# A change to a kernel

A Trainium2 kernel in raw Bass. Each change is traced through the code before it is run; then its result is given, and at the end why.

## The inputs

From the reference program:

~~~python
D_MODEL = 1024
BATCH = 1
SEQ = 512
DEPTH = 2
GRID_W = 64
CTX_LEN = 256
HEAD_DIM = 64
NA_HEADS = 8
NA_WIN_H = 8
NA_WIN_W = 16
GQA_Q_HEADS = 8
GQA_KV_HEADS = 2
GQA_REP = GQA_Q_HEADS // GQA_KV_HEADS
NA_WIDTH = NA_HEADS * HEAD_DIM
GQA_Q_WIDTH = GQA_Q_HEADS * HEAD_DIM
GQA_KV_WIDTH = GQA_KV_HEADS * HEAD_DIM
IN_SIZES = (NA_WIDTH, NA_WIDTH, NA_WIDTH, GQA_Q_WIDTH, GQA_KV_WIDTH, GQA_KV_WIDTH, D_MODEL, D_MODEL)
IN_COLS = sum(IN_SIZES)
IN_SPLITS = tuple(int(v) for v in np.cumsum(IN_SIZES)[:-1])
D_FF = -(-(8 * D_MODEL) // (3 * 256)) * 256
Q_BLOCK = 128
ROPE_THETA = 10000.0
EPS = 1e-6
SCALE = HEAD_DIM ** -0.5
DEPTH_2 = 1
CHUNK = 64
PLE_DIM = 256
D_MIX = D_MODEL
D_CONV = D_MIX // 2
D_LRU = D_MIX - D_CONV
CONV_HEADS = 8
LRU_HEADS = 8
LRU_HEAD_DIM = D_LRU // LRU_HEADS
CONV_WIDTH = 31
LRU_CONV_WIDTH = 4
LRU_C = 8.0
N_GROUPS = 4
EXPERTS_PER_GROUP = 8
N_EXPERTS = N_GROUPS * EXPERTS_PER_GROUP
TOP_K = 2
D_EXPERT = D_MODEL // 2
ROUTE_BLOCK = 128
def setup_inputs(seed=0):
    out = dict(first_inputs(seed))
    for name, value in second_inputs(seed + 1).items():
        if name != "x":
            out[name + "_2"] = value
    return out
def setup_inputs(seed=0):
    import zlib
    import numpy as np
    out = dict(_drawn_inputs(seed))
    spreads = {}
    factors = {'norm1': 4.526,
     'na_rpb': 4.149,
     'q_gain': 8.0,
     'k_gain': 8.0,
     'conv_dw_b_2': 2.967,
     'conv_ln_b_2': 3.854,
     'lru_b_r_2': 8.0,
     'lru_b_i_2': 13.361,
     'b_group_2': 4.986,
     'b_expert_2': 5.378,
     'g_ple_2': 7.754,
     'g_ple_proj_2': 2.884}
    for name, (base, spread) in spreads.items():
        noise = np.random.default_rng([zlib.crc32(name.encode()), seed]).standard_normal(out[name].shape)
        drawn = base * np.exp(spread * noise) if base else spread * noise
        out[name] = __import__('jax').numpy.asarray(drawn.astype(out[name].dtype))
    for name, factor in factors.items():
        out[name] = (out[name] * factor).astype(out[name].dtype)
    return out
~~~

## The kernel

This version passes the check below. Parts that the changes do not touch are left out, as marked.

~~~python
import concourse.bass as bass
from concourse import mybir
from contextlib import ExitStack
import numpy as np
P = 128
D = 1024
KD = D // P
NL, NC = 512, 256
T = NL + NC
LAYERS = 2
FF = 2816
KF = FF // P
# ... lines 13 to 16 left out
RING = 2
SLOT = KD * 256
KH = KF // 2
FFQ = (6, KH - 6)
# ... lines 21 to 26 left out
EVACUATION = {"mod_head": "-", "mod_rest": "-", "merge": "AAVVAAVV", "w_o": "V", "ffn_in0": "AV", "ffn_in1": "AV",
              "ffn_out0": "--VV", "ffn_out1": "--VV", "w_in2": "A", "w_out2": "V"}
DIRECT = ("mod_head", "mod_rest")
SLOT0 = {}
# ... lines 31 to 33 left out
for _l in range(LAYERS + 1):
    for _name, _count in layer_slots(_l) if _l < LAYERS else [("w_in2", 8), ("w_out2", 4)]:
        SLOT0[_l, _name] = len(CHUNKS)
# ... lines 37 to 54 left out
def splits(s):
    return sum(SPLIT[:s + 1])
# ... lines 57 to 80 left out
EVICTS = {"na": "AV", "ctx": "V", "gqa": "VAV"}
# ... lines 82 to 102 left out
def build(nc, stream, vecs, consts, xT, ctxT, bias, experts, router, router_b, lru_w, w_ple, pT, w_gate, out):
# ... lines 104 to 110 left out
    with es:
# ... lines 112 to 117 left out
        X = sb("X", [P, KD, T])
# ... lines 119 to 124 left out
        ring = at("ring", 0, RING * SLOT).rearrange("p (r n) -> p r n", n=SLOT)
        h_parts = at("h_parts", 4096, 2 * KD * T, f32r)
        B = at("first_block", B0, 26112)
        BR = at("half_slots", B0 + 22016, 4 * D, f32r)
# ... lines 129 to 142 left out
        tokens_up = at("tokens_up", 14336 + 24576, 3 * D, f32r)
# ... lines 144 to 158 left out
        fg = sb("final_and_mix_gain", [P, KD])
# ... lines 160 to 162 left out
        def view(t, at, *shape):
            n = int(np.prod(shape))
            ap = t[:, at:at + n]
            return ap.rearrange("p (a b) -> p a b", b=shape[-1]) if len(shape) == 2 else ap
        HS = [view(h_parts, i * KD * T, KD, T) for i in range(2)]
        SR = [view(BR, i * 2 * D, 2, D) for i in range(2)]
        KU = view(BR, 256, 5, T)
        KL = [view(kn_low, 0, 4, T)[:, t, :] for t in range(4)] + [kg_low[:, :]]
        KNA, Y = view(B, 0, 4, T), view(B, 3072, 8, T)
        QNA, QG = view(B, 3072, 4, T), view(B, 6144, 4, T)
        KG = view(B, 9216, 1, T)
        V = view(B, 9984, 6, 640)
        RAWH, SQH, NGH, CGH = (view(B, 13824 + i * 1536, 2, T) for i in range(4))
        PBN, PTN = view(B, 13824, 3, 512), view(B, 15360, 2, 1024)
        VS, BIAS = view(B, 17408, 3, 512), view(B, 19200, 4, 768)
        PTG, PBG = view(B, 13824, 2, 2 * T), view(B, 19200, 3, T)
# ... lines 179 to 181 left out
        RAW, SQ, CG = view(B, 0, 2, T), view(B, 1536, 2, T), view(B, 3072, 2, T)
        NG = SQ
        TM = view(B, 4608, 4, T)
# ... lines 185 to 192 left out
        H2 = [view(h2_parts, i * KD * NL, KD, NL) for i in range(2)]
        MIX = [view(mix_up, 0, KD, NL), view(mix_low, 0, KD, NL)]
        ps = [es.enter_context(nc.psum_tensor(f"ps{i}", [P, 1024], fp32)) for i in range(4)]
# ... lines 196 to 206 left out
        loaded = [sem(f"slot{r}_loaded") for r in range(RING)]
        steps = sem("steps_done")
# ... lines 209 to 221 left out
        hi_done = sem("upper_parts_ready")
        lo_done = sem("both_parts_ready")
# ... lines 224 to 276 left out
        WP = view(scr, 5120, 2, D)
# ... lines 278 to 286 left out
        def token_part(x, c, q):
            if x == 0 and c < 3:
                return tokens_up[:, c * D + q * 4 * P:c * D + (q + 1) * 4 * P].rearrange("p (a b) -> p a b", a=2)
# ... lines 290 to 293 left out
            at = (c - 2) * D + q * 4 * P
# ... lines 295 to 335 left out
            return (PBN if ALL_PAIRS[u // 2][1][0] else PBG)[:, u % 3, :]
        def p_turned(g):
            return (PTN if ALL_PAIRS[g][1][0] else PTG)[:, g % 2, :]
        def score_cols(g):
            pair = ALL_PAIRS[g][1]
            at = 512 * (g % 2) if kind(pair) != "gqa" else 0
            return slice(at, at + width(pair))
        def scores_free(g):
            near = [kind(ALL_PAIRS[x][1]) for x in (g, g - 1) if x >= 0]
            return 2 * g if "gqa" in near else 2 * g - 2
        def bias_rows(h, qb):
            at = 19200 + 768 * (h % 4) + 256 * (0, 1, 1, 2)[qb]
            return B[:, 18944:2 * at - 18944].rearrange("p (two n) -> p two n", two=2)[:, :, 0:256]
        def in_grid(ap):
            return ap.rearrange("p (r b c) -> p b r c", r=8, b=8)
        def in_blocks(ap):
            return ap.rearrange("p (b r c) -> p b r c", b=8, r=8)
        def updating_step(n, m):
            if n % 2:
                return 2 * SLOT0[n // 2, "w_o"] + m
            return 2 * SLOT0[n // 2 - 1, "ffn_out1"] + 4 * (m // 2) + 2 + m % 2
        def raw_half(s):
# ... lines 358 to 365 stand in the diff
            if isinstance(i, int):
                return evacuated(who, s + per * i)
            return (evacuated(who, s + per) - evacuated(who, s)) * i + evacuated(who, s)
        @block.sync
        def _(sp):
            def load(n, i=0):
                m = n - RING
                if m >= 0 and SPLIT[2 * m]:
                    sp.wait_ge(lo_done, 8 * i + splits(2 * m + 1))
                elif m >= 0:
                    sp.wait_ge(steps, 8 * i + (2 * m + 2))
                k = CHUNKS[n]
                sp.dma_start(ring[:, n % RING, 0:k * 256],
                             stream[ds(4 * i + n, 1), :, 0:k * 256].rearrange("a p n -> p (a n)"))\
                  .then_inc(loaded[n % RING], 16)
            def load_phase(n0, count):
                for n in range(n0, n0 + min(count, 4)):
                    load(n)
                rounds = count // 4 - 1
                if rounds > 0:
                    with sp.Fori(1, 1 + rounds) as i:
# ... lines 387 to 390 left out
            def load_at(n, i):
                m = n + 4 - RING
                if SPLIT[2 * m]:
                    sp.wait_ge(lo_done, 8 * i + (splits(2 * m + 1) - 8))
                else:
                    sp.wait_ge(steps, 8 * i + (2 * m - 6))
                k = CHUNKS[n]
                sp.dma_start(ring[:, n % RING, 0:k * 256],
                             stream[ds(4 * i + n, 1), :, 0:k * 256].rearrange("a p n -> p (a n)"))\
                  .then_inc(loaded[n % RING], 16)
# ... lines 401 to 403 left out
            load_phase(SLOT0[2, "w_in2"], 8)
            load_phase(SLOT0[2, "w_out2"], 4)
            sp.wait_ge(steps, 2 * N_STREAM)
# ... lines 407 to 420 left out
            for k in range(KD):
                sp.wait_ge(x_upd, 9 + k)
                sp.dma_start(out[k * P:(k + 1) * P, :], X[:, k, 0:NL]).then_inc(xo, 16)
            sp.wait_ge(xo, 16 * KD)
        @block.tensor
        def _(pe):
            def wait_slot(n, extra=0):
                pe.wait_ge(loaded[n % RING], 16 * (n // RING + 1) + extra)
            def wait_half(s, extra=0):
                u = previous_user(s)
                if u:
                    pe.wait_ge(evac[u[0]], u[1] + extra)
            def half_free(s, per=0, i=0):
                if isinstance(i, int):
                    wait_half(s + per * i)
                else:
                    who, count = previous_user(s + per)
                    inc = evacuated(who, s + per) - evacuated(who, s)
                    pe.wait_ge(evac[who], inc * i + (count - inc))
            def product(s, parts, nt, per=0, i=0, tile=0, start=True, stop=True, ready=None):
                pe.wait_ge(lo_done, per * i + splits(s))
                last_k = CHUNKS[s // 2] - 1
                for k in range(last_k + 1):
                    if ready:
                        ready(k)
                    for a, b in pieces(nt):
                        for n, (x, y) in enumerate(((0, 0), (0, 1), (1, 0))):
# ... lines 448 to 459 stand in the diff
            kept = []
            def mod_turn():
                tile, l = kept[-1]
                pe.wait_ge(mod_kept, len(kept))
                for half in range(2):
                    c = 768 + 96 * l + 2 * (tile + half)
                    last = nc.tensor.matmul(ps[3][:, c:c + 2], mrow[:, half * P:(half + 1) * P], fold, start=True, stop=True)
                last.then_inc(mod_turned, 1)
            def mod_slot(n, tile, l, first=False):
                if not first:
                    mod_turn()
                wait_slot(n)
                w = ring[:, n % RING, :].rearrange("p (k n) -> p k n", n=256)
                for k in range(KD):
                    g = 32 * (k % 4)
                    last = nc.tensor.matmul(ps[3][g:g + 32, 512:768], sc2[:, k, :], w[:, k, :], start=k < 4, stop=k >= 4)
                last.then_inc(steps, 2)
                kept.append((tile, l))
            def spread_sum(n, nt):
                pe.wait_ge(summed, 7 * n + 7)
                pe.wait_ge(squared, 8 * n + 8)
# ... lines 481 to 494 left out
            for l in range(LAYERS):
# ... lines 496 to 531 left out
                for j in range(18):
                    s = s0 + j
                    wait_half(s)
                    product(s, HS, ntq if j < 4 or 10 <= j < 14 else T, ready=h_tile(2 * l) if j == 0 else None)
# ... lines 536 to 545 left out
                NP = len(pairs)
# ... lines 547 to 625 left out
                for i in range(NP + 2):
                    ready = range(len(EVICTS[kind(pairs[i - 1])])) if 1 <= i <= NP else []
                    wide = i < NP and kind(pairs[i]) == "gqa"
                    if wide:
                        turn(i - 1, ready[:1])
                    if i < NP:
                        scores(i)
                    if not wide:
                        turn(i - 1, ready[:1])
# ... lines 635 to 640 left out
                    turn(i - 1, ready[1:])
# ... lines 642 to 644 left out
                def merge_round(i):
                    for j in range(4):
                        for half in range(2):
                            s = s0 + 2 * j + half
                            half_free(s, 8, i)
                            if j % 2 == 0:
                                product(s, HS, nt, 8, i)
                            else:
                                tile = 0 if j == 1 else 4
                                first = isinstance(i, int) and half == 0
                                product(s, YS2, nt, 8, i, tile,
                                        ready=(lambda k: pe.wait_ge(y_lo, 16 * l + tile + k + 1)) if first else None)
# ... lines 657 to 660 left out
                for j in range(8):
                    wait_half(s0 + j)
                    product(s0 + j, MS2, nt, ready=(lambda k: pe.wait_ge(y_lo, 16 * l + 9 + k)) if j == 0 else None)
                spread_sum(2 * l + 1, nt)
                for hf in range(2):
                    s0 = 2 * SLOT0[l, f"ffn_in{hf}"]
                    def ffn_in_slots(j0, j1, i=0):
                        for j in range(2 * j0, 2 * j1):
                            half_free(s0 + j, 4, i)
                            product(s0 + j, HS, nt, 4, i, ready=h_tile(2 * l + 1) if hf == 0 and j == 0 else None)
# ... lines 671 to 675 left out
                    def ffn_out_round(i):
                        for j in range(4):
# ... lines 678 to 680 left out
                            product(s0 + j, GS, nt, 4, i, FFQ[0] * (j // 2), start=j < 2, stop=j >= 2,
                                    ready=(lambda k: pe.wait_ge(gs_lo, done + FFQ[0] * (j // 2) + k + 1)) if first else None)
# ... lines 683 to 697 left out
            def first_tiles(k):
# ... lines 699 to 701 left out
            def before_last(k):
# ... lines 703 to 715 left out
            def convolve(n):
                t = PE_CONV[n]
                pe.wait_ge(scaled, SCALED["u", t])
                for d in range(TAPS):
                    c = n * TAPS + d
                    pe.wait_ge(diag, c + 1)
                    nc.tensor.matmul(ps[n][:, NL:2 * NL], DG[c], UC[:, t, d:d + NL], start=d == 0,
                                     stop=d == TAPS - 1).then_inc(conv_p, 1)
            def conv_mean():
                pe.wait_ge(gact, 8)
                pe.wait_ge(conv_k, 3)
                pe.wait_ge(conv_kp, 1)
                for t in range(4):
                    last = nc.tensor.matmul(ps[2][:, 0:NL], onesm, CV[:, t, :], start=t == 0, stop=t == 3)
                last.then_inc(lnm, 1)
            def conv_variance():
                for t in range(4):
                    pe.wait_ge(lns, t + 1)
                    last = nc.tensor.matmul(ps[3][:, 0:NL], onesm, TH[:, t, :], start=t == 0, stop=t == 3)
                last.then_inc(lnm, 1)
            s0 = 2 * SLOT0[2, "w_in2"]
# ... lines 737 to 746 stand in the diff
                    conv_mean()
                if j == 12:
                    conv_variance()
            s0 = 2 * SLOT0[2, "w_out2"]
            for j in range(8):
                s = s0 + j
                wait_half(s)
                product(s, MIX, NL, ready=(lambda k: pe.wait_ge((mix_loc, mix_lo)[k // 4], k % 4 + 1)) if j == 0 else None)
            spread_sum(4, NL)
            pe.wait_ge(r_in, 32)
            pe.wait_ge(h2, 8)
            for c in range(4):
                for k in range(KD):
                    last = nc.tensor.matmul(ps[3][:, c * 64:c * 64 + NR], H[:, k, c * P:(c + 1) * P], WR[:, k, :],
                                            start=k == 0, stop=k == KD - 1)
            last.then_inc(rl, 1)
            for c in range(3):
                if c < 2:
                    wait_half(2 * N_STREAM + c)
                for k in range(KD):
                    last = nc.tensor.transpose(ps[c][:, k * P:(k + 1) * P], H[:, k, c * P:(c + 1) * P], ident)
# ... lines 768 to 807 left out
            with pe.Fori(0, total) as i:
# ... lines 809 to 831 left out
                for kk in range(2):
                    q = 8 + 2 * kk
                    pe.wait_ge(m_load[q // 2], 32 * i + 32)
                    for k in range(2):
                        for n in range(2):
                            for x in range(2):
                                w = MR[:, q + x, k * D + 512 * n:k * D + 512 * n + 512]
# ... lines 839 to 886 left out
        def _(act):
            act.dma_start(vec[:, :], vecs).then_inc(inputs, 16)
            act.dma_start(cst[:, :], consts).then_inc(inputs, 16)
            for k in range(KD):
                act.dma_start(X[:, k, 0:NL], xT[k * P:(k + 1) * P, :]).then_inc(x_loaded, 16)
                act.dma_start(X[:, k, NL:T], ctxT[k * P:(k + 1) * P, :]).then_inc(x_loaded, 16)
# ... lines 893 to 896 left out
            def keep_mod(n):
                act.wait_ge(steps, 2 * n + 2)
                act.activation(mrow[:, :], ps[3][:, 512:768], ACT.Copy).then_inc(mod_kept, 1)
            def squares(n, nt, tiles=range(KD)):
                for m in tiles:
# ... lines 902 to 911 left out
                    act.activation(CGS[n][:, m % 2, 0:nt], X[:, m, 0:nt], ACT.Square).then_inc(squared, 1)
# ... lines 913 to 915 left out
            def upper_h(l, which, nt):
                n = 2 * l + which
                for k in range(KD):
# ... lines 919 to 925 left out
                    if k % 2:
                        last.then_inc(h_sum, 1)
                        act.wait_ge(h_sum, 4 * n + k // 2 + 1)
                        last = act.activation(HS[0][:, k, 0:nt], TM[:, k % 4, 0:nt], ACT.Copy)
                    last.then_inc(h_hi, 1)
            def upper(s, per=0, i=0):
                if not is_split(s):
                    return
                act.wait_ge(loaded[(s // 2) % RING], 4 * per * i + 16 * (s // 4 + 1))
                act.wait_ge(steps, per * i + (s - 1))
                act.activation(part(0, s), raw_half(s), ACT.Copy).then_inc(hi_done, 1)
            def gained(m):
                act.wait_ge(evac["V"], evacuated("V", updating_step(4, m)))
                act.wait_ge(small_q, LAYERS + 1)
                act.activation(H2[0][:, m, :], X[:, m, 0:NL], ACT.Copy, scale=fg[:, m:m + 1]).then_inc(y2_hi, 1)
                if m >= 2:
                    act.wait_ge(both_sums, 2 * m - 2)
                act.activation(SQP[:, m % 2, :], X[:, m, 0:NL], ACT.Square).then_inc(both_sq, 1)
                act.activation(SQP[:, 2 + m % 2, :], X[:, m, 0:NL], ACT.Square, scale=vcol("final_norm", m))\
# ... lines 945 to 947 left out
            for l in range(LAYERS):
                ntq = T if l == 0 else NL
                if l == 0:
                    upper(2 * SLOT0[0, "gq"])
                    upper(2 * SLOT0[0, "gq"] + 1)
                root(2 * l, T)
                upper_h(l, 0, T)
                def step_done(s):
                    upper(s + 2)
                    act.wait_ge(steps, s + 1)
                def keep_head(t):
# ... lines 959 to 964 left out
                    act.activation(RAWH[:, t % 2, 0:nt], ps[s % 2][:, 0:nt], ACT.Copy).then_inc(evac["A"], 1)
# ... lines 966 to 972 left out
                def keep_v_features(j, s):
# ... lines 974 to 980 left out
                    act.activation(RAWH[:, (j + 1) % 2, 0:T], ps[s % 2][:, 0:T], ACT.Copy).then_inc(evac["A"], 1)
                def keep_v(j):
# ... lines 983 to 985 left out
                    last = act.activation(V[:, :, at:at + P], ps[2][:, 0:T].rearrange("p (c n) -> p c n", n=P), ACT.Copy)
                    if j:
                        last = act.activation(VS[:, :, at:at + P], ps[3][:, 0:3 * P].rearrange("p (c n) -> p c n", n=P),
                                              ACT.Copy)
# ... lines 990 to 997 left out
                for j in range(4):
                    step_done(s + j)
                    act.activation(KNA[:, j, :], ps[(s + j) % 2][:, 0:T], ACT.Copy).then_inc(evac["A"], 1)
# ... lines 1001 to 1003 left out
                for j in range(4):
                    step_done(s + j)
                    act.activation(QNA[:, j, 0:ntq], ps[(s + j) % 2][:, 0:ntq], ACT.Copy, scale=QSCALE)\
# ... lines 1007 to 1014 left out
                NP = len(pairs)
                g0 = G0[l]
                slot = SLOT0[l, "mod_rest"]
                def upper_k(t):
                    src = KNA[:, t, :] if t < 4 else KG[:, 0, :]
                    act.activation(KU[:, t, :], src, ACT.Copy).then_inc(k_hi, 1)
                def keep_turned(i, groups):
                    for n in groups:
                        j = GROUP0[g0 + i] + n
                        if GROUP_BY[j] == "A":
                            act.wait_ge(s_tr, j + 1)
                            act.activation(p_turned(g0 + i)[:, 512 * n:512 * n + 512],
                                           ps[2][:, 512 * (j % 2):512 * (j % 2) + 512], ACT.Copy).then_inc(s_pt["A"], 1)
                def soften(i, half):
# ... lines 1029 to 1035 left out
                    act.activation(p_rows(u)[:, 0:width(pairs[i])], ps[half][:, score_cols(g)], ACT.Exp,
                                   bias=small[:, 0, u % 8:u % 8 + 1], scale=-1.0 if kind(pairs[i]) == "na" else 1.0,
                                   accum_out=small[:, 1, u % 8:u % 8 + 1]).then_inc(s_exp, 1)
                act.wait_ge(g_q, 5 * (l + 1))
                act.wait_ge(steps, 2 * SLOT0[l, "mod_rest"])
                upper_k(0)
                for i in range(NP + 2):
                    ready = range(len(EVICTS[kind(pairs[i - 1])])) if 1 <= i <= NP else []
                    wide = i < NP and kind(pairs[i]) == "gqa"
                    if not wide:
                        keep_turned(i - 1, ready[:1])
# ... lines 1047 to 1049 left out
                    keep_turned(i - 1, ready if wide else ready[1:])
                    if i >= 2:
# ... lines 1052 to 1055 left out
                        act.activation(yn[:, :, :], ps[3][:, 2 * P * (g % 2):2 * P * (g % 2) + 2 * P], ACT.Copy)\
# ... lines 1057 to 1064 left out
                upper(s0)
                upper(s0 + 1)
                act.wait_ge(s_y, g0 + NP)
                for k in range(KD):
                    act.activation(YS2[0][:, k, 0:nt], Y[:, k, 0:nt], ACT.Copy).then_inc(y_hi, 1)
                def gates(i):
                    for j in range(4):
                        for half in range(2):
                            s = s0 + 2 * j + half
                            upper(s + 2, 8, i)
                            if j % 2:
                                continue
                            act.wait_ge(steps, 8 * i + (s + 1))
# ... lines 1078 to 1085 left out
                act.wait_ge(steps, 2 * SLOT0[l, "w_o"])
                for k in range(KD):
                    act.wait_ge(merged, 8 * l + k + 1)
                    act.activation(MS2[0][:, k, 0:nt], M[:, k, 0:nt], ACT.Copy).then_inc(y_hi, 1)
                for m in range(KD):
                    upper(2 * SLOT0[l, "w_o"] + m + 2)
# ... lines 1092 to 1094 left out
                for hf in range(2):
                    s0 = 2 * SLOT0[l, f"ffn_in{hf}"]
                    done = (2 * l + hf) * KH
                    def hidden(j0, j1, i=0):
                        for j in range(j0, j1):
                            s = s0 + 2 * j
                            upper(s + 2, 4, i)
                            act.wait_ge(steps, 4 * i + (s + 1))
                            if j >= 2:
                                act.wait_ge(gs_lo, 2 * i + (done + j - 1))
                            act.activation(RAW[:, j % 2, 0:nt], ps[0][:, 0:nt], ACT.Silu).then_inc(evac["A"], 1)
                            upper(s + 3, 4, i)
                            act.wait_ge(evac["V"], ev("V", s + 1, 4, i))
                            if isinstance(i, int):
                                dst, src = GS[0][:, j, 0:nt], RAW[:, j % 2, 0:nt]
                            else:
                                dst, src = GS[0][:, ds(2 * i + j, 1), 0:nt], RAW[:, j % 2:j % 2 + 1, 0:nt]
                            act.activation(dst, src, ACT.Copy).then_inc(gs_hi, 1)
                    hidden(0, 3)
                    with act.Fori(0, (KH - 3) // 2) as i:
                        hidden(3, 5, i)
                    s0 = 2 * SLOT0[l, f"ffn_out{hf}"]
                    if hf == 0:
                        for j in range(16):
                            upper(s0 + j + 2)
                    else:
                        for j in range(16):
                            upper(s0 + j + 2)
                            if j % 4 >= 2 and l == 0:
                                squares(2, T, [2 * (j // 4) + j % 2])
                            elif j % 4 >= 2:
                                gained(2 * (j // 4) + j % 2)
# ... lines 1127 to 1146 stand in the diff
                    act.wait_ge(scaled, SCALED[{"g": "u", "v": "u", "x": "x", "l": "l"}[kind], t])
                act.activation(RW[:, i % 4, :], ps[s % 2][:, 0:NL], ACT.Copy).then_inc(evac["A"], 1)
            def conv_gate(i):
                act.wait_ge(scaled, SCALED[MIX_HALVES[i]])
                act.activation(RW[:, i % 4, :], RW[:, i % 4, :], ACT.Sigmoid).then_inc(sig_ok, 1)
            def lru_gelu(t):
                act.wait_ge(scaled, SCALED["l", t])
                act.activation(in_grid(GL[:, t, :]), in_blocks(RW[:, (12 + t) % 4, :]), ACT.Gelu_apprx_tanh).then_inc(gl_ok, 1)
            def diagonal(c):
                t, d = PE_CONV[c // TAPS], c % TAPS
                act.activation(DG[c], ident, ACT.Copy, scale=vcol("conv_w", 4 * d + t)).then_inc(diag, 1)
            def first_taps(t):
                act.wait_ge(scaled, SCALED["u", t])
                act.activation(CV[:, t, :], UC[:, t, 0:NL], ACT.Identity, scale=vcol("conv_w", t), bias=vcol("conv_b", t))\
                   .then_inc(tap_a, 1)
                if t == 2:
                    act.wait_ge(conv_k, 1)
                act.activation(CVB[t % 2], UC[:, t, 1:1 + NL], ACT.Copy, scale=vcol("conv_w", 4 + t)).then_inc(tap_a, 1)
            def first_short_taps():
                for t in range(4):
                    act.wait_ge(scaled, SCALED["x", t])
                    act.activation(XR[:, t, :], XL[:, t, 0:NL], ACT.Identity, scale=vcol("lru_w", t), bias=vcol("lru_b", t))\
# ... lines 1169 to 1176 left out
            act.activation(RS, ps[2][:, 0:NL], ACT.Copy).then_inc(rs_kept, 1)
            act.activation(RS1, ps[2][:, NL:2 * NL], ACT.Copy).then_inc(rs_kept, 1)
# ... lines 1179 to 1202 left out
            for t in range(4):
                act.wait_ge(gact, 2 * t + 1)
                act.activation(TH[:, t, :], LA[:, t, :], ACT.Tanh, scale=lam8[:, 6, t:t + 1]).then_inc(lth, 1)
            for t in range(4):
                act.wait_ge(lth, t + 1)
                act.activation(LA[:, t, :], LA[:, t, :], ACT.Exp, scale=lam8[:, 7, t:t + 1]).then_inc(lexp, 1)
# ... lines 1209 to 1220 left out
            act.activation(LNR, ps[3][:, 0:NL], ACT.Sqrt, bias=epsc[:, 0:1], scale=2.0).then_inc(lnr, 1)
            raw(13)
            for t in range(4):
                act.wait_ge(lnn, t + 1)
                act.activation(CV[:, t, :], CV[:, t, :], ACT.Silu, scale=vcol("ln_g", t), bias=vcol("ln_b", t))\
                   .then_inc(yconv, 1)
                act.wait_ge(yconv, t + 1)
                act.activation(in_blocks(MIX[0][:, t, :]), in_grid(CV[:, t, :]), ACT.Copy).then_inc(mix_hi, 1)
            def lru_upper(t):
                act.wait_ge(ylru, t + 1)
                act.activation(in_blocks(MIX[0][:, 4 + t, :]), in_grid(LH[:, t, :]), ACT.Copy).then_inc(mix_hi, 1)
# ... lines 1232 to 1241 left out
            for m in range(KD):
                upper(2 * SLOT0[2, "w_out2"] + m + 2)
                squares(4, NL, [m])
            root(4, NL)
            for c in range(4):
# ... lines 1247 to 1251 left out
                for q in range(2):
                    act.activation(token_part(0, c, q), ps[c % 3][:, 512 * q:512 * q + 512].rearrange("p (a b) -> p a b", a=2),
                                   ACT.Copy).then_inc(htk_a, 1)
            act.wait_ge(r_ok, 1)
            total = act.value_load(total_i[0:1, 0:1], min_val=PAIRS, max_val=PAIRS * (NL // CAP))
            def gathered(half, n):
                act.wait_ge(m_xg, 2 * n + (half - 1))
                act.activation(XT[:, half, :], ps[0][:, 512 * half:512 * half + 512], ACT.Copy).then_inc(m_xt, 1)
            def keep_tokens(n):
                act.wait_ge(m_tt, 2 * n)
                act.activation(scr[:, 512:1024], ps[0][:, 512:1024], ACT.Copy).then_inc(m_xga, 1)
            def slot_weights(n):
                act.wait_ge(m_selt, n)
                act.activation(SELT, ps[3][:, 0:512], ACT.Copy, accum_out=wslot[:, 0:1]).then_inc(m_w, 1)
# ... lines 1266 to 1269 left out
            with act.Fori(0, total) as i:
# ... lines 1271 to 1274 left out
                act.activation(scr[:, 3072:3584], ps[3][:, 512:1024], ACT.Copy).then_inc(m_gk, 1)
                act.wait_ge(m_w, i + 1)
                act.wait_ge(m_steps, 12 * i + 12)
                act.activation(YP[0], ps[2][:, :].rearrange("p (a b) -> p a b", a=2), ACT.Copy, scale=wslot[:, 0:1])\
# ... lines 1279 to 1285 left out
            for m in range(KD):
                squares(5, NL, [m])
                act.wait_ge(e_pe, m + 1)
                act.activation(EB[:, m, :], ps[m % 2][:, 0:NL], ACT.Copy).then_inc(e_k, 1)
# ... lines 1290 to 1303 left out
        def _(pool):
# ... lines 1305 to 1316 left out
            def lower(s, per=0, i=0):
                if not is_split(s):
                    return
                pool.wait_ge(hi_done, per * i + splits(s))
                nc.gpsimd.tensor_tensor(part(1, s), raw_half(s), part(0, s).bitcast(fp32), ALU.subtract)\
                    .then_inc(lo_done, 1)
            def lower_h(n, nt):
                for k in range(1, KD, 2):
                    pool.wait_ge(h_hi, 8 * n + k + 1)
                    nc.gpsimd.tensor_tensor(HS[1][:, k, 0:nt], TM[:, k % 4, 0:nt], HS[0][:, k, 0:nt].bitcast(fp32),
                                            ALU.subtract).then_inc(h_lop, 1)
# ... lines 1328 to 1341 left out
            for l in range(LAYERS):
# ... lines 1343 to 1348 left out
                for j in range(18):
# ... lines 1350 to 1352 left out
                    if j == 8:
                        pool.wait_ge(g_q, 5 * (l + 1))
                        nc.gpsimd.memset(B[:, 18944:19200], 0.0).then_inc(no_bias, 1)
# ... lines 1356 to 1358 left out
                NP = len(pairs)
                g0 = G0[l]
                def query_parts(i):
# ... lines 1362 to 1368 left out
                    nc.gpsimd.tensor_tensor(q_parts[:, 2 + g % 2, :], src, q_parts[:, g % 2, :].bitcast(fp32),
                                            ALU.subtract).then_inc(q_lo, 1)
# ... lines 1371 to 1373 left out
                pool.wait_ge(steps, 2 * SLOT0[l, "mod_rest"])
# ... lines 1375 to 1405 left out
                    s0 = 2 * SLOT0[l, f"ffn_out{hf}"]
                    if hf == 0:
                        for j in range(16):
                            lower(s0 + j + 2)
                    else:
                        for j in range(16):
                            if j < 14:
                                lower(s0 + j + 2)
                            if j % 4 >= 2 and l == 0:
                                sum_squares(2, T, [2 * (j // 4) + j % 2])
                            if j >= 14:
                                lower(s0 + j + 2)
            s0 = 2 * SLOT0[2, "w_in2"]
            pool.wait_ge(steps, s0)
            nc.gpsimd.memset(WB, 0.0).then_inc(wb_zero, 1)
            pool.wait_ge(wb_zero, 1)
            for j in range(2):
                lower(s0 + j + 2)
            for j in range(8):
                lo = (j % 2) * HD
                for g in range(2):
                    pool.dma_start(WB[lo:lo + HD, g, j // 2, lo:lo + HD], lru_w[g, j]).then_inc(wb_in, 16)
            pool.dma_start(WR[:, :, :].rearrange("p k n -> p (k n)"), router).then_inc(r_in, 16)
            pool.dma_start(rb[:, :], router_b).then_inc(r_in, 16)
            for j in range(16, 18):
                lower(s0 + j)
            for m in range(KD):
                sum_squares(4, NL, [m])
                lower(2 * SLOT0[2, "w_out2"] + m + 2)
            for n in (5, 6):
                sum_squares(n, NL)
        @block.vector
        def _(dve):
            def rstd(n, nt):
                dve.wait_ge(rooted, n + 1)
                nc.vector.reciprocal(rms[:, 0:nt // P], rms[:, 0:nt // P]).then_inc(rstd_ok, 1)
                dve.wait_ge(rstd_ok, 2 * n + 1)
                c = nt // P
                nc.vector.tensor_tensor(NGS[n][:, 1, 0:nt].rearrange("p (c n) -> p c n", n=P),
                                        ident[:, None, :].to_broadcast([P, c, P]),
                                        rms[:, 0:c, None].to_broadcast([P, c, P]), ALU.mult).then_inc(rstd_ok, 1)
                dve.wait_ge(spread, n + 1)
            def times_rstd(n, nt):
                l, which = n // 2, n % 2
                rstd(n, nt)
                dve.wait_ge(mod_ready, n + 1)
                def kinds():
                    return [(kind, a, b) for kind, (a, b) in enumerate(((0, NL), (NL, nt))) if a < b]
                def lower_h(k):
                    dve.wait_ge(h_hi, 8 * n + k + 1)
                    for kind, a, b in kinds():
                        last = nc.vector.scalar_tensor_tensor(out=HS[1][:, k, a:b], in0=TM[:, k % 4, a:b],
                                                              scalar=mod[:, 48 * l + 24 * which + k, kind:kind + 1],
                                                              in1=HS[0][:, k, a:b].bitcast(fp32), op0=ALU.add,
                                                              op1=ALU.subtract)
                    last.then_inc(h_lov, 1)
                for k in range(KD):
                    if k >= 4:
                        dve.wait_ge((h_lov, h_lop)[k % 2], 4 * n + (k - 4) // 2 + 1)
                    for kind, a, b in kinds():
                        last = nc.vector.scalar_tensor_tensor(out=TM[:, k % 4, a:b], in0=X[:, k, a:b],
# ... lines 1467 to 1488 left out
            def mod_gain(l, which):
                for kind in range(2):
                    a = 48 * l + 24 * which + 8
                    ins = nc.vector.scalar_tensor_tensor(out=amod[:, 2 * l + which, :, kind], in0=mod[:, a:a + 8, kind],
                                                         scalar=1.0, in1=vcol(f"norm{which + 1}{l}", 0, 8),
                                                         op0=ALU.add, op1=ALU.mult)
                    ins.then_inc(mod_ready, 1) if kind else None
            dve.wait_ge(inputs, 32)
            nc.vector.tensor_tensor(fg[:, :], vcol("final_norm", 0, KD), vcol("g_mix", 0, KD), ALU.mult).then_inc(small_q, 1)
            for l in range(LAYERS):
                nc.vector.tensor_scalar(qg8[:, l:l + 1], vcol(f"q_gain{l}"), QSCALE, None, ALU.mult).then_inc(small_q, 1)
            for n in range(8):
                dve.wait_ge(steps, 2 * n + 2)
# ... lines 1502 to 1505 left out
            for l in range(LAYERS):
# ... lines 1507 to 1535 left out
                NP = len(pairs)
                g0 = G0[l]
                def lower_k(t):
                    dve.wait_ge(k_hi, 5 * l + t + 1)
                    nc.vector.tensor_tensor(KL[t], KNA[:, t, :] if t < 4 else KG[:, 0, :], KU[:, t, :].bitcast(fp32),
                                            ALU.subtract).then_inc(k_lo, 1)
# ... lines 1542 to 1548 left out
                def largest(i, half):
# ... lines 1550 to 1556 left out
                    if kind(pairs[i]) == "na":
# ... lines 1558 to 1561 left out
                        nc.vector.tensor_tensor_reduce(out=xs, in0=xs, in1=bias_rows(h, qb), scale=-1.0, scalar=3e38,
                                                       op0=ALU.add, op1=ALU.min, accum_out=top).then_inc(s_mx, 1)
                    else:
                        nc.vector.tensor_reduce(top, x, AX.X, ALU.max, negate=True).then_inc(s_mx, 1)
                lower_k(0)
                for i in range(NP + 2):
                    ready = range(len(EVICTS[kind(pairs[i - 1])])) if 1 <= i <= NP else []
                    wide = i < NP and kind(pairs[i]) == "gqa"
                    if wide:
                        keep_turned(i - 1, ready[:1])
# ... lines 1572 to 1574 left out
                    keep_turned(i - 1, ready[1:] if wide else ready)
# ... lines 1576 to 1590 left out
                def lower_y(parts, src, first):
                    for k in range(KD):
                        dve.wait_ge(y_hi, first + k + 1)
                        nc.vector.tensor_tensor(parts[1][:, k, 0:nt], src[:, k, 0:nt], parts[0][:, k, 0:nt].bitcast(fp32),
                                                ALU.subtract).then_inc(y_lo, 1)
                lower_y(YS2, Y, 16 * l)
                def products(i):
                    for j in (1, 3):
                        for half in range(2):
                            s = s0 + 2 * j + half
                            dve.wait_ge(steps, 8 * i + (s + 1))
# ... lines 1602 to 1616 left out
                def update(s, g0, m):
                    dve.wait_ge(steps, s + 1)
                    for kind, (a, b) in enumerate(((0, NL), (NL, nt))):
# ... lines 1620 to 1622 left out
                        last = nc.vector.scalar_tensor_tensor(out=X[:, m, a:b], in0=ps[s % 2][:, a:b], scalar=gate,
                                                              in1=X[:, m, a:b], op0=ALU.mult, op1=ALU.add)
# ... lines 1625 to 1628 left out
                for hf in range(2):
                    s0 = 2 * SLOT0[l, f"ffn_in{hf}"]
                    done = (2 * l + hf) * KH
                    def hidden(j0, j1, i=0):
                        for j in range(j0, j1):
                            s = s0 + 2 * j + 1
                            dve.wait_ge(steps, 4 * i + (s + 1))
# ... lines 1636 to 1644 left out
                            nc.vector.tensor_tensor(dst, g, hi.bitcast(fp32), ALU.subtract).then_inc(gs_lo, 1)
# ... lines 1646 to 1649 left out
                    for j in range(4):
                        for half in range(2):
                            update(s0 + 4 * j + 2 + half, 40, 2 * j + half)
                            if l == 1 and hf == 1:
                                m = 2 * j + half
                                dve.wait_ge(y2_hi, m + 1)
                                nc.vector.scalar_tensor_tensor(out=H2[1][:, m, :], in0=X[:, m, 0:NL], scalar=fg[:, m:m + 1],
                                                               in1=H2[0][:, m, :].bitcast(fp32), op0=ALU.mult,
                                                               op1=ALU.subtract).then_inc(y2_lo, 1)
# ... lines 1659 to 1663 left out
            def link(ins):
                links[0] += 1
                ins.then_inc(chain, 1)
                dve.wait_ge(chain, links[0])
            def plain_norm(n, name):
                rstd(n, NL)
                for k in range(KD):
                    nc.vector.scalar_tensor_tensor(out=H[:, k, 0:NL], in0=X[:, k, 0:NL], scalar=vcol(name, k),
# ... lines 1672 to 1706 left out
                for d in range(first, last):
                    src, w = UC[:, t, d:d + NL], vcol("conv_w", 4 * d + t)
                    dst = (CV[:, t, :], CVB[t % 2])[d % 2]
                    if d < 4:
                        dve.wait_ge(tap_a, (1, 3, 9)[t] + d % 2)
                    else:
                        dve.wait_ge(conv_t, taps[0] - 1)
                    nc.vector.scalar_tensor_tensor(out=dst, in0=src, scalar=w, in1=dst, op0=ALU.mult, op1=ALU.add)\
                        .then_inc(conv_t, 1)
                    taps[0] += 1
                if last == TAPS:
                    dve.wait_ge(conv_t, taps[0])
                    nc.vector.tensor_tensor(CV[:, t, :], CV[:, t, :], CVB[t % 2], ALU.add).then_inc(conv_k, 1)
                    kept[0] += 1
            def short_convolution():
                for e in range(1, LTAPS):
                    for t in range(4):
                        if e == 1:
                            dve.wait_ge(tap_a, 4 + t + 1)
                        else:
                            dve.wait_ge(xr_t, 4 * (e - 2) + t + 1)
# ... lines 1728 to 1734 stand in the diff
                half = RW[:, i % 4, :]
                if i == 4:
                    nc.vector.memset(XL[:, :, 0:LTAPS - 1], 0.0)
                if kind in "gl":
                    nc.vector.tensor_tensor(half, half, RS, ALU.mult).then_inc(scaled, 1)
                elif kind == "x":
                    nc.vector.tensor_tensor(in_grid(XL[:, t, LTAPS - 1:LTAPS - 1 + NL]), in_blocks(half), in_blocks(RS),
                                            ALU.mult).then_inc(scaled, 1)
                else:
                    gate_half = RW[:, (i - 1) % 4, :]
                    dve.wait_ge(sig_ok, (1, 2, 4, 3)[t])
                    nc.vector.tensor_tensor(gate_half, gate_half, RS, ALU.mult).then_inc(scaled, 1)
                    dve.wait_ge(scaled, SCALED["s", t])
                    nc.vector.tensor_tensor(in_grid(UC[:, t, TAPS - 1:TAPS - 1 + NL]), in_blocks(half), in_blocks(gate_half),
                                            ALU.mult).then_inc(scaled, 1)
            scale_half(0)
            scale_half(1)
            convolve(0, 2, 10)
            scale_half(2)
            scale_half(3)
            convolve(0, 10, 17)
# ... lines 1756 to 1794 left out
            for t in range(4):
                dve.wait_ge(mix_hi, t + 1)
                nc.vector.tensor_tensor(in_blocks(MIX[1][:, t, :]), in_grid(CV[:, t, :]),
                                        in_blocks(MIX[0][:, t, :].bitcast(fp32)), ALU.subtract).then_inc(mix_loc, 1)
# ... lines 1799 to 1808 left out
            for t in range(4):
                dve.wait_ge(mix_hi, 4 + t + 1)
                nc.vector.tensor_tensor(in_blocks(MIX[1][:, 4 + t, :]), in_grid(LH[:, t, :]),
                                        in_blocks(MIX[0][:, 4 + t, :].bitcast(fp32)), ALU.subtract).then_inc(mix_lo, 1)
            dve.wait_ge(steps, 2 * SLOT0[2, "w_out2"])
            for m in range(KD):
                nc.vector.scalar_tensor_tensor(out=X[:, m, 0:NL], in0=X[:, m, 0:NL], scalar=vcol("final_norm", m), in1=RS1,
                                               op0=ALU.mult, op1=ALU.mult).then_inc(xr_ok, 1)
            for m in range(KD):
                s = 2 * SLOT0[2, "w_out2"] + m
                dve.wait_ge(steps, s + 1)
                dve.wait_ge(xr_ok, m + 1)
                nc.vector.tensor_tensor(X[:, m, 0:NL], ps[s % 2][:, 0:NL], X[:, m, 0:NL], ALU.add).then_inc(evac["V"], 1)
# ... lines 1822 to 1833 left out
            def hottest(hot, vals, eq, cand, top, best, n):
                link(nc.vector.tensor_reduce(top, vals, AX.X, ALU.max))
                link(nc.vector.tensor_tensor(eq, vals, over(top, n), ALU.is_equal))
                idx = eidx[:, 0:n][:, None, :].to_broadcast([P, 4, n])
                link(nc.vector.scalar_tensor_tensor(out=cand, in0=eq, scalar=100.0, in1=idx, op0=ALU.mult,
                                                    op1=ALU.subtract))
                link(nc.vector.tensor_reduce(best, cand, AX.X, ALU.max))
# ... lines 1841 to 1847 left out
            nc.vector.tensor_tensor(GSH, g4, over(gmax, NG4), ALU.subtract).then_inc(re1, 1)
# ... lines 1849 to 1857 left out
            nc.vector.tensor_tensor(dif, m2, m1, ALU.subtract).then_inc(re1, 1)
            def lower_tokens(c):
                for q in range(2):
# ... lines 1861 to 1864 left out
                    if n == 2:
                        nc.vector.tensor_tensor(low, whole.rearrange("p (a b) -> p a b", a=2),
                                                token_part(0, c, q).bitcast(fp32), ALU.subtract).then_inc(htk_v, 1)
                    else:
                        nc.vector.tensor_tensor(low, whole.rearrange("p (a b) -> p a b", a=4),
                                                tokens_up[:, c * D + q * 512:c * D + q * 512 + 512].bitcast(fp32)
                                                .rearrange("p (a b) -> p a b", a=4), ALU.subtract).then_inc(htk_v, 1)
# ... lines 1872 to 1874 left out
            link(nc.vector.tensor_reduce(gsum, GSH, AX.X, ALU.add))
# ... lines 1876 to 1889 left out
            link(nc.vector.tensor_reduce(gmax[:, 0:1], cnt, AX.X, ALU.max))
# ... lines 1891 to 1893 left out
            link(nc.vector.tensor_reduce(gmax[:, 1:2], passes, AX.X, ALU.add))
# ... lines 1895 to 1927 left out
            with dve.Fori(0, total) as i:
# ... lines 1929 to 1932 left out
                nc.vector.scalar_tensor_tensor(out=YP[1], in0=ps[2][:, :].rearrange("p (a b) -> p a b", a=2),
                                               scalar=wslot[:, 0:1], in1=YP[0].bitcast(fp32), op0=ALU.mult,
                                               op1=ALU.subtract).then_inc(m_ysv, 1)
                keep_tokens(i + 2)
                for m in range(KD):
                    dve.wait_ge(m_sc, 8 * i + (m + 1))
                    nc.vector.tensor_tensor(X[:, m, 0:NL], scatter_bank(m), X[:, m, 0:NL], ALU.add).then_inc(m_add, 1)
# ... lines 1940 to 1949 left out
            for m in range(KD):
# ... lines 1951 to 1953 left out
                nc.vector.tensor_tensor(X[:, m, 0:NL], X[:, m, 0:NL], PG[:, m % 2, :], ALU.add).then_inc(x_upd, 1)
            rstd(6, NL)
            for k in range(KD):
                nc.vector.scalar_tensor_tensor(out=X[:, k, 0:NL], in0=X[:, k, 0:NL], scalar=vcol("g_final", k),
# ... lines 1958 to 1962 left out
def lay_out(x):
# ... lines 1964 to 1970 left out
    for l in range(LAYERS):
# ... lines 1972 to 1979 left out
        gq = gq.reshape(D, 8, HD)[:, order].reshape(D, 512)
# ... lines 1981 to 1986 left out
        pb = slots(x["w_pb"][l].reshape(8, HD, D)[order].reshape(512, D))
        put(l, "merge", [b[j:j + 1] for j in range(4) for b in (ga, pa, gb, pb)])
        put(l, "w_o", [slots(x["w_o"][l])])
        wf = x["w_ffn_in"][l].reshape(D, 2, KF, P).transpose(0, 2, 1, 3).reshape(D, KF * 256)
        wo = x["w_ffn_out"][l].reshape(2, KH * P, D)
# ... lines 1992 to 2013 left out
    w = x["w_in_2"][0].reshape(D, 4, 4, P)
    put(2, "w_in2", [slots(np.concatenate([w[:, "vgxl".index(kind), t] for kind, t in MIX_HALVES], axis=1))])
# ... lines 2016 to 2019 left out
    experts = np.concatenate([chunks(x["w1_2"][0], D, 4), chunks(x["w3_2"][0], D, 4), chunks(x["w2_2"][0], D // 2, 2)],
# ... lines 2021 to 2039 left out
def constants():
# ... lines 2041 to 2044 left out
    c[:, 128:256] = 1.0 / D
# ... lines 2046 to 2062 left out
def kernel(**inputs):
# ... lines 2064 to 2069 left out
    outT = nc.dram_tensor("outT", (D, NL), fp32, kind="ExternalOutput").ap()
# ... lines 2071 to 2073 left out
~~~

## The check

Each version is built for the chip and then run in the instruction-level simulator with its race detector on. The run must end, and the outputs must be finite and agree with the reference within bounds. A version can fail by a data race, a semaphore race, a deadlock, NaN or inf, wrong values, a read of memory that it has not written, or a refusal by the build. The simulator fills memory that was never written with NaN and refuses most reads of bytes that still belong to an earlier tile.

## Change 1, to the kernel above

~~~diff
--- before.py
+++ after.py
@@ -358,8 +358,6 @@
             n = s // 2
             w = ring[:, n % RING, 0:CHUNKS[n] * 256].rearrange("p (k n) -> p k n", n=256)
             return w[:, :, (s % 2) * P:(s % 2 + 1) * P]
-        def gained_half(s):
-            return view(B, 22016 + (s % 2) * D, KD, P)
         def part(x, s):
             return SR[x][:, s % 2, 0:CHUNKS[s // 2] * P].rearrange("p (k n) -> p k n", n=P)
         def ev(who, s, per=0, i=0):
@@ -448,12 +446,6 @@
                             last = nc.tensor.matmul(ps[s % 2][:, a:b], part(x, s)[:, k, :], parts[y][:, tile + k, a:b],
                                                     start=start and k == 0 and n == 0,
                                                     stop=stop and k == last_k and n == 2)
-                last.then_inc(steps, 1)
-            def plain_product(s):
-                pe.wait_ge(lo_done, splits(s))
-                for k in range(KD):
-                    last = nc.tensor.matmul(ps[s % 2][:, 0:NL], gained_half(s)[:, k, :], X[:, k, 0:NL], start=k == 0,
-                                            stop=k == KD - 1)
                 last.then_inc(steps, 1)
             def h_tile(n):
                 return lambda k: pe.wait_ge((h_lov, h_lop)[k % 2], 4 * n + k // 2 + 1)
@@ -737,10 +729,7 @@
             for j in range(16):
                 s = s0 + j
                 wait_half(s)
-                if j < 4:
-                    product(s, H2, NL, ready=(first_tiles, before_last)[j] if j < 2 else None)
-                else:
-                    plain_product(s)
+                product(s, H2, NL, ready=(first_tiles, before_last)[j] if j < 2 else None)
                 if j == 11:
                     lru_gates()
                     convolve(0)
@@ -1127,20 +1116,9 @@
             act.wait_ge(lam_a, 1)
             act.activation(lam8[:, 1, :], lam8[:, 0, :], ACT.Exp).then_inc(lam_e, 1)
             s0 = 2 * SLOT0[2, "w_in2"]
-            def gained_weights(s):
-                act.wait_ge(loaded[(s // 2) % RING], 16 * (s // 4 + 1))
-                act.wait_ge(steps, s - 1)
-                act.wait_ge(lo_done, splits(s - 1))
-                for k in range(KD):
-                    ins = act.activation(gained_half(s)[:, k, :], raw_half(s)[:, k, :], ACT.Copy, scale=fg[:, k:k + 1])
-                    if k >= KD - 2:
-                        ins.then_inc((hi_done, lo_done)[k - KD + 2], 1)
             def raw(i):
                 s = s0 + i
-                if 2 <= i < 14:
-                    gained_weights(s + 2)
-                else:
-                    upper(s + 2)
+                upper(s + 2)
                 act.wait_ge(steps, s + 1)
                 if i >= 4:
                     kind, t = MIX_HALVES[i - 4]
@@ -1728,7 +1706,13 @@
                         nc.vector.scalar_tensor_tensor(out=XR[:, t, :], in0=XL[:, t, e:e + NL], scalar=vcol("lru_w", 4 * e + t),
                                                        in1=XR[:, t, :], op0=ALU.mult, op1=ALU.add)\
                             .then_inc(xr_t if e < LTAPS - 1 else lconv, 1)
+            def lower_weights(s):
+                dve.wait_ge(hi_done, splits(s))
+                dve.wait_ge(lo_done, splits(s - 1))
+                nc.vector.tensor_tensor(part(1, s), raw_half(s), part(0, s).bitcast(fp32), ALU.subtract).then_inc(lo_done, 1)
             def scale_half(i):
+                if 3 <= i < 15:
+                    lower_weights(2 * SLOT0[2, "w_in2"] + i + 1)
                 kind, t = MIX_HALVES[i]
                 dve.wait_ge(evac["A"], evacuated("A", 2 * SLOT0[2, "w_in2"] + i))
                 dve.wait_ge(rs_kept, 1)
~~~

### Trace

1. The hunks in order.
   - Helpers: `gained_half`, an fp32 view of `B` at 22016 + (s % 2) * 1024, goes.
   - PE: `plain_product` goes. It waited on `lo_done` and read `gained_half` and `X`.
   - PE, second-block loop: all 16 halves now call `product(s, H2, NL, ...)`, reading `part(0, s)`, `part(1, s)`, `H2[0]` and `H2[1]` into `ps[s % 2]`.
   - ACT: `gained_weights` goes, with its increments of `hi_done` and `lo_done`. `raw(i)` always calls `upper(s + 2)`.
   - DVE: new `lower_weights`, called for i = 3..14 on half s0+i+1. It writes `part(1, s)` and increments `lo_done`.

2. Coverage of the halves. With s0 = `2 * SLOT0[2, "w_in2"]`, Pool lowers s0+2 and s0+3 (`for j in range(2): lower(s0 + j + 2)`). DVE lowers s0+4 (i = 3) to s0+15 (i = 14), and Pool lowers s0+16 and s0+17 (`for j in range(16, 18)`). ACT raises s0+4 in `raw(2)` and s0+15 in `raw(13)`. Each half from s0+2 to s0+17 has one upper and one lower part. Halves 4 to 15 formerly added one to each of `hi_done` and `lo_done` on ACT, so the totals in `splits` are unchanged.

3. Values and operands. `plain_product` multiplied weights scaled by `fg` with `X`; `H2` holds X times `fg` in two parts, by `gained` and the DVE statement that increments `y2_lo`. The result agrees algebraically. The DVE subtraction has three SBUF operands over all 128 partitions, which is legal and the same form as Pool's `lower`.

4. Does DVE overwrite `part(1, s)` while PE reads it? The slot is `SR[1][:, s % 2]`, last read by product s-2. `upper(s)` first waits `steps` at s-1, so product s-2 is finished, and DVE waits `hi_done` at `splits(s)`. The chain PE, ACT, DVE orders it. The same chain carries the wait on `loaded` to DVE's read of `raw_half(s)`.

5. Is `H2` still intact for halves 4 to 15? Its readers formerly ended at j = 3. The placement of `h2_parts` and most of what shares its bytes is in lines left out, so this stays open and carries no verdict.

6. Can the new dependency cycle? Product s0+4 needs `scale_half(3)`, whose lowering needs `raw(2)` and therefore product s0+2; that goes forward. Product s0+12 needs the lowering in `scale_half(11)`. `conv_mean`, just before product 12, already depends on the convolution and gate work that consumes the earlier halves. Product 13 needs `scale_half(12)`, while ACT stops at `raw(13)` for product 13 before its later Silu loop. The position of `scale_half(12)` on DVE is in lines left out, so no cycle is shown.

7. Increment order on `lo_done`, first trips. Let L = `splits(s0 + 15)`. DVE's lowering of s0+4 waits `lo_done` at `splits(s0 + 3)` = L-12, so Pool's lowerings of s0+2 and s0+3 come before it. For s0+5 the wait is L-11, met by DVE's own previous increment. A middle half, s0+10, waits L-6 and makes L-5. So the entry from Pool to DVE is guarded by `dve.wait_ge(lo_done, splits(s - 1))`.

8. Last trips: does anything guard the return from DVE to Pool? DVE lowers s0+15 at the start of `scale_half(14)`, taking `lo_done` from L-1 to L. Pool's next `lower(s0 + 16)` waits only `pool.wait_ge(hi_done, per * i + splits(s))`, with per = 0, then increments `lo_done`. Nothing in `lower` waits on `lo_done`.

9. Could the ACT chain supply that order? `hi_done` reaches `splits(s0 + 16)` through `upper(s0 + 16)` at the start of `raw(14)`. That waits `steps` at s0+15, meaning product 14 is complete. Product 14 needed lowering only through s0+14, so `lo_done` at L-1 suffices.
   Its `loaded` wait concerns the first chunk of w_out2. The load of that chunk waits on lowering of the chunk two earlier, halves s0+12 and s0+13, so `loaded` does not cover s0+15 either.
   The `scaled` wait in `raw(14)` concerns `MIX_HALVES[10]` and comes after the upper copy.

10. Could an unseen ACT wait before `raw(14)` depend on later DVE work? After lowering s0+15, `scale_half(14)` immediately waits `evac["A"]` for half 14, which `raw(14)` increments at its end. DVE work beyond that point therefore cannot precede the start of `raw(14)`. An unseen wait on `lo_done` itself is not evidenced. The Trainium skill says that engines run in parallel and synchronize only through semaphores, so program order on DVE places nothing on Pool.

11. The consequence in numbers. With `lo_done` at L-1, DVE may be busy in `scale_half(13)`. Product 14 ends, ACT raises s0+16, and Pool lowers it, making L. PE's product 15 waits `pe.wait_ge(lo_done, per * i + splits(s))`, which is L, and may start while `part(1, s0 + 15)` still holds half s0+13. On the other schedule DVE supplies L. Two unordered increments from two engines can meet one wait.
    The load of the second w_out2 chunk also waits at L, so it could overwrite the ring slot while DVE still reads `raw_half(s0 + 15)`.

12. Why the kernel before the change was ordered here: ACT's `gained_weights(s0 + 15)` in `raw(13)` incremented `lo_done`, and only later did the same engine's `upper(s0 + 16)` follow. That upper copy waited on product 14, and Pool's increment followed through `hi_done`. On strict-FIFO ACT the upper copy comes after the gained copy. Moving the increment to DVE removed this link.

13. Weighing. The unordered `lo_done` increments for s0+15 and s0+16 follow from printed lines and exist on every schedule as a missing order. The stale read of `part(1, s0 + 15)` and the early ring load are data races that result. The `H2` lifetime and the place of `scale_half(12)` remain unseen. The forecast is a semaphore race on `lo_done`, with a data race as the nearest alternative.

Verdict before the run: it fails with a semaphore race (chance of passing: 14 in 100).

### Result

The version failed with a semaphore race.

~~~text
SemaphoreRace: SP (I-595) waits for semaphore $118 both_parts_ready >= 284, which can be met by DVE (I-18206) (incremented it to 283), DVE (I-18226) (incremented it to 284) and also by DVE (I-18206) (incremented it to 283), Pool (I-15981) (incremented it to 285): on hardware the wait may pass after either.
~~~

## Trying a fix

Steps 8 and 11 found this fault: L is 284. DVE's 283 and 284 are halves s0+14 and s0+15; Pool's 285 is `lower(s0 + 16)`. SP's wait is the ring load. Pool must wait for 284 first; `lower` itself needs no wait for other halves.

~~~diff
--- before.py
+++ after.py
@@ -1406,4 +1406,5 @@
             pool.dma_start(WR[:, :, :].rearrange("p k n -> p (k n)"), router).then_inc(r_in, 16)
             pool.dma_start(rb[:, :], router_b).then_inc(r_in, 16)
+            pool.wait_ge(lo_done, splits(s0 + 15))
             for j in range(16, 18):
                 lower(s0 + j)
~~~

The wait puts Pool's 285 after both DVE increments that SP and PE count, so neither wait can pass early. No count changes. DVE's lowering of s0+15 needs only `upper(s0 + 15)` and its own chain, not Pool's s0+16, so no cycle appears. The remaining risk is a hidden one: the lifetime of `H2`, or of the lower half slots, against buffers whose placement is in lines left out. Chance of passing: 77 in 100.

The patched version passed the check.

The run confirms that the wait removes the reported race and that this version passes with no later fault; the patched version was not run on a chip. The patch cures the fault. It gives up only Pool's freedom to lower s0+16 while DVE still lowers s0+15. A wait for the same count on ACT before `upper(s0 + 16)` would also order Pool, through `hi_done`; no run tested that. The try's statement that no cycle appears also rested on DVE lines before `scale_half(14)` that are left out; the patched run ended, which settles it for the simulator.

## Why change 1 failed

The rule is that an increment which a wait for at least a count did not count is safe when it is ordered after that wait, or after the increments that the wait counted. Pool's for s0+16 was ordered after neither.

Before the change, `gained_weights(s0 + 15)` on ACT incremented `lo_done` before the same engine's `upper(s0 + 16)` released Pool.

A chip could be harmed (not run). If Pool goes first, SP's load may overwrite `raw_half(s0 + 15)` under DVE, and product s0+15 may read an old `part(1, s)`. The Trainium skill says engines synchronize only through semaphores.

The trace in hindsight. The forecast was right. Steps 8 to 10 decided it, and they hold. The recount holds too: halves 4 to 15 are twelve increments, so `splits(s0 + 3)` is L-12. Step 11 named PE's wait first and the w_out2 load second; the checker reported SP's. The points of steps 5 and 6 were left open because they rested on lines that are left out. The patched version also uses `H2` for all sixteen halves and ends its run, which answers both open questions in the simulator only. Its added wait rules out the stale read and the early ring load of step 11.

To carry over. When increments of a counting semaphore move to another engine, check at both handovers that each increment which a wait did not count is ordered after the increments that the wait counted, or after the wait itself. A wait by the new engine for the previous engine's last increment is one way to get that order. A guard on entry does not order the return.
